# A change to a kernel

A Trainium2 kernel in raw Bass. Each change is traced through the code before it is run; then its result is given, and at the end why.

## The inputs

From the reference program:

~~~python
D_MODEL = 1024
BATCH = 1
SEQ = 512
DEPTH = 2
N_A = DEPTH // 2
N_B = DEPTH - N_A
H_A = 4
DK_A = D_MODEL // H_A
DV_A = 2 * DK_A
WIDTH_A = H_A * DV_A
CHUNK = 128
ROPE_BASE_A = 10000.0
H_B = 16
QK_NOPE = 128
QK_ROPE = 64
V_HEAD = 128
Q_LORA = 768
KV_LORA = 512
WIDTH_B = H_B * V_HEAD
Q_BLOCK = 128
ROPE_BASE_B = 10000.0
IN_A = H_A * DK_A * 2 + WIDTH_A + WIDTH_A
IN_B = Q_LORA + WIDTH_B
DEEPNORM_ALPHA = (2.0 * DEPTH) ** 0.25
DEEPNORM_BETA = (8.0 * DEPTH) ** -0.25
DEPTH_2 = 1
MIX_WIDTH = D_MODEL
POOL_WIDTH = MIX_WIDTH // 2
POOL_WINDOWS = (2, 4, 8, 16)
N_POOL_GROUPS = len(POOL_WINDOWS)
POOL_GROUP = POOL_WIDTH // N_POOL_GROUPS
NA_WIDTH = MIX_WIDTH - POOL_WIDTH
NA_HEAD_DIM = 64
NA_HEADS = NA_WIDTH // NA_HEAD_DIM
GRID_W = 64
WIN_ROWS = 8
WIN_COLS = 16
COL_BLOCK = 16
COL_BAND = 2 * WIN_COLS
N_COL_BLOCKS = GRID_W // COL_BLOCK
D_FF = 4 * D_MODEL
IN_WIDTH = POOL_WIDTH + 3 * NA_WIDTH
EPS = 1e-6
_drawn_inputs = setup_inputs
def setup_inputs(seed=0):
    out = dict(first_inputs(seed))
    for name, value in second_inputs(seed + 1).items():
        if name != "x":
            out[name + "_2"] = value
    return out
def setup_inputs(seed=0):
    import zlib
    import numpy as np
    out = dict(_drawn_inputs(seed))
    spreads = {}
    factors = {'b_q_norm': 8.0,
     'kv_norm': 8.0,
     'norm_mix_g_2': 4.723,
     'norm_mlp_g_2': 3.364,
     'final_g_2': 2.868}
    for name, (base, spread) in spreads.items():
        noise = np.random.default_rng([zlib.crc32(name.encode()), seed]).standard_normal(out[name].shape)
        drawn = base * np.exp(spread * noise) if base else spread * noise
        out[name] = __import__('jax').numpy.asarray(drawn.astype(out[name].dtype))
    for name, factor in factors.items():
        out[name] = (out[name] * factor).astype(out[name].dtype)
    return out
~~~

## The kernel

This version passes the check below. Parts that the changes do not touch are left out, as marked.

~~~python
from collections import namedtuple
from contextlib import ExitStack
import numpy as np
import concourse.bass as bass
from concourse import mybir
F32 = mybir.dt.float32
F32R = mybir.dt.float32r
BF16 = mybir.dt.bfloat16
ALU = mybir.AluOpType
ACT = mybir.ActivationFunctionType
AX = mybir.AxisListType.X
P = 128
SEQ = 512
DM = 1024
TT = SEQ // P
KX = DM // P
# ... lines 17 to 19 left out
MASKED = -1e30
HA, DKA, DVA = 4, 256, 512
VT = DVA // P
HB, NOPE, ROPE, VH = 16, 128, 64, 128
QLORA, KVLORA = 768, 512
KQ, KC = QLORA // P, KVLORA // P
PAIRS = HB // 2
SCALE_B = float(NOPE + ROPE) ** -0.5
# ... lines 28 to 39 left out
PAD = 8
# ... lines 41 to 44 left out
PAN = 2048
QK_REST = 320
# ... lines 47 to 51 left out
WO = L0 + 8
UP = WO + 4
END = UP + 16
# ... lines 55 to 59 left out
PK = 4
# ... lines 61 to 64 left out
AO = Seven(2, 0, 0, END, 0, (8, 8, 8, 8), ((0, 1), (2, 3), (4, 5), (6, 7), (0, 1), (2, 3), (6, 7)))
BO = Seven(2, 14, 14, END + 8, 8, (36, 36, 36, 36), ((2, 3), (4, 5), (6, 7), (0, 1), (2, 3), (4, 5), (6, 7)))
# ... lines 67 to 70 left out
HALF = SEQ // 2
# ... lines 72 to 74 left out
Q_ORDER = (3, 0, 2, 1)
TURNS = [(0, 3), (0, 0), (0, 2), (0, 1), (1, 3), (1, 2), (1, 1), (2, 3), (2, 2), (3, 3)]
# ... lines 77 to 88 stand in the diff
    order = ((0, 0), (0, 1), (1, 0), (1, 1)) if q == 0 else ((0, 0), (1, 0), (0, 1), (1, 1))
    return tuple((q, kk, c) for kk, c in order)
# ... lines 91 to 103 left out
def program(nc, t, out):
    with ExitStack() as ctx:
# ... lines 106 to 126 left out
        with ExitStack() as h:
            vs_a = sb("vs_a", [P, 2, 2, PK, HALF], F32R, h)
# ... lines 129 to 134 left out
        xhi = sb("xhi", [P, KX, SEQ], F32R)
        xlo = sb("xlo", [P, KX, SEQ], F32R)
        with ExitStack() as h:
            vs_b = sb("vs_b", [P, 2, 2, PK, HALF], F32R, h)
        xres = sb("xres", [P, TT, DM])
# ... lines 140 to 147 left out
        oT = sb("oT", [P, HA * VT, SEQ], F32, first_layer)
# ... lines 149 to 152 left out
            v_hi = sb("v_hi", [P, TT, DVA], F32R, h)
# ... lines 154 to 156 left out
            gate = sb("gate", [P, TT, DVA], F32, h)
            s_hi = sb("s_hi", [P, TRI], F32R, h)
            s_lo = sb("s_lo", [P, TRI], F32R, h)
            decay = sb("decay", [P, SEQ], F32, h)
            rope_a = sb("rope_a", [P, 2, SEQ], F32, h)
            work = sb("work", [P, 4, SEQ], F32, h)
            th = sb("th", [P, 2, DVA], F32, h)
# ... lines 164 to 257 left out
        landed = [sem(f"landed{i}") for i in range(2)]
# ... lines 259 to 262 left out
        f_hi = sem("f_hi")
        f_lo = sem("f_lo")
        half_done = sem("half_done")
        aux = {n: sem(f"ld_{n}") for n in ("x", "const", "decay", "kr", "rows", "rows2", "ropeb", "bias",
                                           "edge", "wp", "static", "grow")}
# ... lines 268 to 286 left out
        a_qk = sem("a_qk")
        a_q32 = sem("a_q32")
        a_qkhi = sem("a_qkhi")
        a_qklo = sem("a_qklo")
        a_vhi = sem("a_vhi")
        a_vlo = sem("a_vlo")
        a_s = sem("a_s")
        a_dec = sem("a_dec")
        a_shi = sem("a_shi")
        a_slo = sem("a_slo")
        a_th = sem("a_th")
        a_gt = sem("a_gt")
# ... lines 299 to 301 left out
        a_on = sem("a_on")
        a_m = sem("a_m")
        a_t = sem("a_t")
        a_ot = sem("a_ot")
# ... lines 306 to 327 left out
        b_kr = sem("b_kr")
# ... lines 329 to 335 stand in the diff
        m_q = sem("m_q")
# ... lines 337 to 386 left out
        t_sum = sem("t_sum")
        t_copy = first[3]
# ... lines 389 to 437 left out
        def seven_parts(st, d):
            if st is DN:
                hi, lo = up_set(d + 2)[1:]
            else:
                hi, lo = ((whi[0], wlo[0]), (whi[1], wlo[1]), (whi_a, wlo_a))[d % 3]
# ... lines 443 to 469 left out
        def sum_panel(st, i, g):
            return t["tsum"][st.sums + st.dq * i + g, :, :]
# ... lines 472 to 476 left out
        def parts(p):
            if p in APART:
                return whi_a, wlo_a
# ... lines 480 to 497 stand in the diff
            return pe.matmul(dst, a_lo, b_hi, start=False, stop=stop, skip_group_check=onto)
        block = ctx.enter_context(nc.Block())
        @block.sync
        def _(sp):
            def load(p, width=PAN, n=0):
                if p >= 2:
                    sp.wait_ge(w_lo, 2 * n + 2 * (p - 1))
                sp.dma_start(stage[p % 2][:, 0:width],
                             t["w"][bass.ds(n + p, 1), :, 0:width].rearrange("a p n -> (a p) n")
                             ).then_inc(landed[p % 2], 16)
            xt_view = xres[:, :, :].rearrange("p t (a n) -> p (t a) n", a=2)
            for c, r in enumerate(FIRST_W):
                sp.dma_start(stage[0][:, r], t["w"][0, :, r]).then_inc(first[c] if c < 4 else a_ld[0], 16)
                if c >= 3:
# ... lines 512 to 540 stand in the diff
                    sp.wait_ge(d_tlo, 2 * (st.at + d - 2))
# ... lines 542 to 551 stand in the diff
                seven_load(AO, d)
            for p in range(B0, M0 - 1):
                if p < B0 + 2:
                    sp.wait_ge(d_tlo, 2 * (AO.at + 13 + p - B0))
# ... lines 556 to 641 left out
        def _(pool):
            def split_lo(p, width=PAN, n=0):
                for s in range(2):
                    pool.wait_ge(w_hi, 2 * n + (MORE + 2 * p + s + 1))
                    r = slice(s * width // 2, (s + 1) * width // 2)
                    hi, lo = parts(p)
                    pool.tensor_tensor(lo[:, r], stage[p % 2][:, r], hi[:, r].bitcast(F32), ALU.subtract
                                       ).then_inc(w_lo, 1)
            def add_to_sum(st, i, g, src, copies, sums):
                pool.wait_ge(t_copy, 16 * (copies + 1))
                if sums:
                    pool.wait_ge(t_sum, 16 * sums)
                pool.dma_start(sum_panel(st, i, g), src, accum_op=ALU.add, max_dma_last_dim=8192).then_inc(t_sum, 16)
            def sum_step(st, i, copies, base):
                k, g = divmod(i, st.dq)
                if k == 0:
                    add_to_sum(st, 0, g, block_panel(st, 2, g), copies[0], 0)
                elif k == 1:
                    add_to_sum(st, 2, g, block_panel(st, 3, g), copies[0], 0)
                elif k == 2:
                    add_to_sum(st, 1, g, sum_panel(st, 0, g), copies[1], base + i)
                else:
                    add_to_sum(st, 3, g, sum_panel(st, 1, g), copies[1], base + i)
            def up_sum(k, g):
                pool.wait_ge(t_copy, 16 * ((12, 20)[k] + 1))
                pool.dma_start(t["usum"][k, g, :, :], t["w"][UP + g, :, 0:PAN], accum_op=ALU.add, max_dma_last_dim=8192
                               ).then_inc(t_sum, 16)
            def weights_lo(st, d):
                hi, lo = seven_parts(st, d)
                for b in range(2):
                    r = slice(b * PAN // 2, (b + 1) * PAN // 2)
                    pool.wait_ge(d_thi, 2 * (st.at + d) + b + 1)
                    pool.tensor_tensor(lo[:, r], seven_stage(st, d)[:, r], hi[:, r].bitcast(F32), ALU.subtract
                                       ).then_inc(d_tlo, 1)
            def operand_lo(st, d):
                hi, lo = operand_parts(st, d)
                pool.wait_ge(d_shi, st.op + d + 1)
                pool.tensor_tensor(lo, operand(st, d), hi.bitcast(F32), ALU.subtract).then_inc(d_slo, 1)
            def head_lo(h, j):
                hi, lo = a_parts(h, j)
# ... lines 682 to 709 stand in the diff
                split_lo(p)
# ... lines 711 to 771 left out
        def _(pe):
# ... lines 773 to 850 left out
            def seven(st, d, blocks, dst=None, c0=0, c1=512, start=False):
                s_hi, s_lo = operand_parts(st, d)
                wh, wl = [w.rearrange("p (k n) -> p k n", k=PK) for w in seven_parts(st, d)]
                f, g = divmod(d, st.dq)
                pe.wait_ge(d_slo, st.op + d + 1)
                for kk in range(PK):
                    if kk % 2 == 0:
                        pe.wait_ge(d_tlo, 2 * (st.at + d) + kk // 2 + 1)
                    for a in blocks:
                        r = slice(a * P, (a + 1) * P)
                        to = bank[st.banks[f][a]][:, c0:c1] if dst is None else dst
# ... lines 862 to 872 left out
            A, B, E, O = bank[0:4], bank[4:8], bank[0::2], bank[1::2]
# ... lines 874 to 876 left out
            def head_need(h, j, late):
                if j in BY_POOL:
                    pe.wait_ge(g_plo, 10 * h + 2 * BY_POOL[j] + 1 + late)
                else:
# ... lines 881 to 898 stand in the diff
                x_hi, x_lo = a_operand(j)
                for kk in range(PK):
                    if kk % 2 == 0:
                        head_need(h, j, kk > 0)
                    for a in range(2):
                        r = slice(a * P, (a + 1) * P)
                        last = split_dots(pe, banks[a][:, :], x_hi[:, kk, r], x_lo[:, kk, r], wh[:, kk, :], wl[:, kk, :],
                                          kk == 0 and not onto, kk == PK - 1, onto)
# ... lines 907 to 943 stand in the diff
                        last = split_dots(pe, B[q][:, :], s_hi[:, r], s_lo[:, r], v_hi[:, kt, :], v_lo[:, kt, :],
                                          kt == 0, kt == q)
# ... lines 946 to 955 stand in the diff
                inner(2, (2,))
                pe.wait_ge(a_vlo, 4 * h + 4)
                inner(3, (2, 3))
            def turn_head(h):
                pe.wait_ge(aux["const"], 48)
# ... lines 961 to 965 left out
            wh, wl = panel(A0, KX)
            for k in range(KX):
                c = (0, 1, 2, 2, 3, 3, 4, 4)[k]
                f = [slice(m * P, (m + 1) * P) for m in range(2)]
# ... lines 970 to 998 stand in the diff
            turn_x(xres, n_x, 0, 0)
            seven(AO, 13, (1,)).then_inc(d_pe, 1)
            turn_x(xres, n_x, 0, 1)
# ... lines 1002 to 1009 left out
            for q in range(TT):
                pe.wait_ge(b_clo, q + 1)
                r = slice(q * P, (q + 1) * P)
                for k in range(KX):
                    if q == 0 and k in (0, 3):
                        pe.wait_ge(w_lo, 2 * (M0 - 1) + 1 + (k > 0))
                    if q == 0 and k == KX - 1:
                        pe.wait_ge(b_wl, 8 * HA + 1)
                    wh, wl = ([w[:, k * QK_REST:(k + 1) * QK_REST] for w in parts(M0 - 1)] if k < KX - 1 else
# ... lines 1019 to 1334 left out
        def _(act):
# ... lines 1336 to 1342 left out
            def copy(dst, src, signal, scale=1.0):
                act.activation(dst, src, ACT.Copy, scale=scale).then_inc(signal, 1)
            def operand_hi(st, d):
                f, g = divmod(d, st.dq)
                if d >= 3:
                    act.wait_ge(d_pe, st.op + d - 2)
                if SUM_OF[f] is not None:
                    act.wait_ge(d_sum, st.sums + (2 * UPN + 8 if st is DN else 0) + st.dq * SUM_OF[f] + g + 1)
                copy(operand_parts(st, d)[0], operand(st, d), d_shi)
# ... lines 1352 to 1381 left out
            def copy_b11():
                for g in range(4):
                    act.dma_start(t["usum"][0, g, :, :], t["w"][UP + 4 + g, :, 0:PAN]).then_inc(t_copy, 16)
            def copy_b22():
                for j in range(8):
                    act.dma_start(t["usum"][1, j // 2, :, 1024 * (j % 2):1024 * (j % 2) + 1024].rearrange(
                        "p (a n) -> p a n", a=2),
                        t["w"][UP + 8 + j, :, 0:PAN].rearrange("p (a n) -> p a n", a=2)[:, :, 0:512]).then_inc(t_copy, 16)
# ... lines 1390 to 1472 left out
            for c, r in enumerate(FIRST_W):
                act.wait_ge(first[c] if c < 4 else a_ld[0], 16)
# ... lines 1475 to 1478 left out
            act.wait_ge(f_hi, 5)
            act.sem_inc(g_hi, 2)
            A, B, E, O = bank[0:4], bank[4:8], bank[0::2], bank[1::2]
            X = bank[0:2]
            def head_hi(h, j, ready, count):
                act.wait_ge(*ready)
# ... lines 1485 to 1508 stand in the diff
                    act.wait_ge(a_q32, 4 * h + (m + 1))
# ... lines 1510 to 1565 stand in the diff
                    act.wait_ge(a_on, 4 * h + q + 1)
                    copy(onorm[:, q, :], onorm[:, q, :], a_sc, small[:, 2, q:q + 1])
            def turned_out(h):
                for j in range(VT):
                    act.wait_ge(a_t, 4 * h + j + 1)
                    copy(oT[:, 4 * h + j, :], B[j][:, :], a_ot)
            for h in range(HA):
# ... lines 1573 to 1579 stand in the diff
                if d == 3:
                    turned_out(HA - 1)
                rounded(AO, d)
            act.activation(eps[:, 2:3], eps[:, 0:1], ACT.Sqrt)
            norms(0, ln=0, scratch=gate[:, :, :].rearrange("p (t a) n -> p t (a n)", a=2), round_=1, next_panel=B0,
                  free=d_pe, free1=d_pe, done=AO.at + 13)
            act.wait_ge(n_x, TT)
            act.dma_start(wkr[:, :], t["wkr"]).then_inc(aux["kr"], 16)
# ... lines 1588 to 1594 stand in the diff
                act.activation(c_tok[:, q, :], E[q][:, :], ACT.Square, accum_out=small[:, 3, q:q + 1]
# ... lines 1596 to 1662 left out
                    def tanh(m):
                        act.wait_ge(m_g, c(2, m + 3))
                        act.wait_ge(m_st[m], 32 * it + (16 * s + 16))
                        act.activation(gt[:, m, :], bank[0][:, :], ACT.Tanh, scale=0.5).then_inc(m_th, 1)
# ... lines 1667 to 1924 left out
        def _(dve):
            own = Own(dve, dv)
            def lo_of(dst, src, hi, signal):
                dve.tensor_tensor(dst, src, hi.bitcast(F32), ALU.subtract).then_inc(signal, 1)
# ... lines 1929 to 2189 left out
            A, B, E, O = bank[0:4], bank[4:8], bank[0::2], bank[1::2]
            dve.wait_ge(aux["const"], 48)
# ... lines 2192 to 2198 stand in the diff
                own.mark(dve.tensor_tensor(work[:, 0, :], b0, cos, ALU.mult))
                own.mark(dve.tensor_tensor(work[:, 1, :], b1, sin, ALU.mult))
# ... lines 2201 to 2203 left out
                dve.tensor_tensor(work[:, 0, :], work[:, 0, :], work[:, 1, :], ALU.subtract).then_inc(a_q32, 1)
                dve.tensor_tensor(work[:, 2, :], work[:, 2, :], work[:, 3, :], ALU.add).then_inc(a_q32, 1)
            def rope_lo(h, a):
                for m in range(2):
                    dve.wait_ge(a_qkhi, 4 * h + (2 * a + m + 1))
                    lo_of(qk_lo[:, 2 * a + m, :], work[:, 2 * m, :], qk_hi[:, 2 * a + m, :], a_qklo)
            def head_lo(h, j, b):
# ... lines 2211 to 2217 stand in the diff
                if i == 0:
                    ins = dve.tensor_tensor(x[0], a21, a22, ALU.add)
# ... lines 2220 to 2225 left out
                ins.then_inc(vs_s, 1)
            def operand_sum_lo(i):
                to = (vs_a, vs_a, vs_b, vs_b)[i][:, i % 2]
                src = gate[:, 0:2, :] if i == 2 else gate[:, 2:4, :]
                dve.wait_ge(vs_h, i + 1)
                lo_of(to[:, 1], src.rearrange("p t (a n) -> p (t a) n", a=2), to[:, 0], vs_l)
            def decays(h, i):
# ... lines 2233 to 2248 stand in the diff
                    operand_sum(0)
                    operand_sum(1)
# ... lines 2251 to 2321 stand in the diff
                    dve.wait_ge(a_o, 4 * h + (q + 1))
                    own.mark(dve.bn_stats(stat[:, q, 0, :], B[q][:, :]))
# ... lines 2324 to 2328 left out
                dve.tensor_scalar(small[:, 0, 0:TT], mv[:, :, 1], LN_EPS, 4.0, ALU.add, ALU.mult).then_inc(a_var, 1)
                dve.wait_ge(a_sd, h + 1)
                dve.reciprocal(small[:, 2, 0:TT], small[:, 1, 0:TT])
                dve.wait_ge(a_gt, 4 * h + 4)
                for q in range(TT):
                    dve.scalar_tensor_tensor(out=onorm[:, q, :], in0=B[q][:, :], scalar=mv[:, q, 0:1],
                                             in1=gate[:, q, :], op0=ALU.subtract, op1=ALU.mult).then_inc(a_on, 1)
            for h in range(HA):
# ... lines 2337 to 2346 stand in the diff
            gathers(AO, 0, 13)
            gathers(AO, 0, 14)
            dve.wait_ge(aux["rows"], 16)
# ... lines 2350 to 2357 left out
            dve.wait_ge(aux["ropeb"], 16 * HA + 16)
            def rotate(src, signal):
# ... lines 2360 to 2365 left out
                dve.tensor_tensor(rtmp[:, 0, :], rtmp[:, 0, :], rtmp[:, 1, :], ALU.add).then_inc(signal, 1)
# ... lines 2367 to 2369 left out
            for q in range(TT):
# ... lines 2371 to 2374 left out
                dve.tensor_scalar(small[:, 0, 4 + q:5 + q], small[:, 0, 4 + q:5 + q], 1.0 / QLORA, RMS_EPS, ALU.mult,
                                  ALU.add).then_inc(b_qms, 1)
# ... lines 2377 to 2381 left out
                dve.tensor_scalar(q_tok[:, q, 512:768], E[q][:, 0:256], small[:, 2, 4 + q:5 + q], None, ALU.mult
                                  ).then_inc(b_qtl, 1)
# ... lines 2384 to 2390 stand in the diff
            dve.wait_ge(b_krhi, 2 * HA + 1)
# ... lines 2392 to 2396 left out
            def pairs(it, last=False):
                for s in range(2):
# ... lines 2399 to 2417 left out
                    def softmax(e):
                        for i, q in enumerate(Q_ORDER):
# ... lines 2420 to 2422 left out
                            dve.tensor_tensor_reduce(bank[4 + q][:, 0:w], bank[4 + q][:, 0:w], mask[:, SEQ - w:],
                                                     scale=-SCALE_B, scalar=-MASKED, op0=ALU.add, op1=ALU.min,
# ... lines 2425 to 2437 left out
                    def gates(m):
                        dve.wait_ge(m_th, c(2, m + 1))
                        dve.scalar_tensor_tensor(out=gt[:, m, :], in0=gt[:, m, :], scalar=1.0, in1=bank[0][:, :],
                                                 op0=ALU.add, op1=ALU.mult).then_inc(m_gt, 1)
# ... lines 2442 to 2706 left out
    both = np.concatenate([b22, b21], 2).reshape(8, 2, P, 1024).transpose(0, 2, 1, 3).reshape(8, P, PAN)
# ... lines 2708 to 2711 left out
    at = 0
# ... lines 2713 to 2772 left out
~~~

## The check

Each version is built for the chip and then run in the instruction-level simulator with its race detector on. The run must end, and the outputs must be finite and agree with the reference within bounds. A version can fail by a data race, a semaphore race, a deadlock, NaN or inf, wrong values, a read of memory that it has not written, or a refusal by the build. The simulator fills memory that was never written with NaN and refuses most reads of bytes that still belong to an earlier tile.

## Change 1, to the kernel above

~~~diff
--- before.py
+++ after.py
@@ -77,12 +77,14 @@
 TRI = 1280
 LAST = ((0, 0), (1, 0), (0, 1), (2, 0), (2, 1), (3, 0), (3, 1))
 SPLITS = 9
-A_PANEL = (0, 1, 2, None, None, None, 5, 3, None)
-BY_POOL = {0: 0, 1: 1, 2: 2, 6: 3, 7: 4}
-BY_DVE = {3: 0, 4: 1, 5: 2, 8: 3}
+AQ, A_B11, AK, A_B21, A_B22, A_T1, A_T2, A_T3, A_T4 = range(9)
+A_B12 = 9
+A_PANEL = {AQ: 0, AK: 1, A_B11: 2, A_B21: 3, A_B12: 4, A_B22: 5}
+BY_POOL = {AQ: 0, A_B11: 1, AK: 2, A_B21: 3, A_B22: 4}
+BY_DVE = {A_T1: 0, A_T2: 1, A_T3: 2, A_T4: 3}
 S_ORDER = (3, 2, 1, 0)
 MORE = 2 * (SPLITS * HA - B0)
-LANDED = (16 * 2 * HA, 16 * 3 * HA)
+LANDED = (16 * 2 * HA, 16 * 2 * HA)
 def products(q, j):
     if (q, j) == (0, 1):
         return ((0, 0, 0), (0, 0, 1), (1, 0, 0), (0, 1, 0), (0, 1, 1), (1, 1, 0), (1, 0, 1), (1, 1, 1))
@@ -329,7 +331,7 @@
         b_kr32 = sem("b_kr32")
         b_krhi = sem("b_krhi")
         b_krlo = sem("b_krlo")
-        a_ld = (*landed, aux["ropeb"])
+        a_ld = (*landed, aux["ropeb"], aux["kr"])
         g_hi, g_plo, g_dlo, g_sum = w_hi, w_lo, b_wl, f_lo
         a_sc, a_c, a_k1 = zeros, b_kr, b_krhi
         vs_s, vs_h, vs_l = b_w, b_cms, b_crs
@@ -480,18 +482,22 @@
             i = (p + sum(p > b for b in APART)) % 2
             return whi[i], wlo[i]
         a_stage = (stage[0][:, 0:PAN], stage[1][:, 0:PAN], oT[:, 12:16, :].rearrange("p a n -> p (a n)"))
-        A_STAGE = (0, 1, 2, 2, 2, 1, 0, 1, 2)
+        A_STAGE = {AQ: 0, A_B22: 0, AK: 1, A_B12: 1, A_T3: 1, A_B11: 2, A_T1: 2, A_T2: 2, A_T4: 2, A_B21: 3}
         kept1 = grow[:, :].rearrange("p (a n) -> p a n", a=2)
         xt_k = xres[:, :, :].rearrange("p t (a n) -> p (t a) n", a=2)
+        def a_staged(h, j):
+            if j == A_B21:
+                return (oT[:, 8:12, :] if h == 0 else gate[:, :, :]).rearrange("p a n -> p (a n)")
+            return a_stage[A_STAGE[j]]
         def a_parts(h, j):
             i = (SPLITS * h + j) % 2
             return whi[i][:, 0:PAN], wlo[i][:, 0:PAN]
         def a_operand(j):
             h, t = slice(0, HALF), slice(HALF, SEQ)
-            return {2: (xhi[:, 0:4, h], xlo[:, 0:4, h]), 3: (vs_a[:, 0, 0], vs_a[:, 0, 1]),
-                    4: (vs_a[:, 1, 0], vs_a[:, 1, 1]), 5: (vs_b[:, 0, 0], vs_b[:, 0, 1]),
-                    6: (vs_b[:, 1, 0], vs_b[:, 1, 1]), 7: (xhi[:, 4:8, h], xlo[:, 4:8, h]),
-                    8: (xhi[:, 4:8, t], xlo[:, 4:8, t])}[j]
+            return {A_B11: (xhi[:, 0:4, h], xlo[:, 0:4, h]), A_T1: (vs_a[:, 0, 0], vs_a[:, 0, 1]),
+                    A_T2: (vs_a[:, 1, 0], vs_a[:, 1, 1]), A_T3: (vs_b[:, 0, 0], vs_b[:, 0, 1]),
+                    A_B22: (vs_b[:, 1, 0], vs_b[:, 1, 1]), A_B21: (xhi[:, 4:8, h], xlo[:, 4:8, h]),
+                    A_T4: (xhi[:, 4:8, t], xlo[:, 4:8, t])}[j]
         def split_dots(pe, dst, a_hi, a_lo, b_hi, b_lo, start, stop, onto=False):
             pe.matmul(dst, a_hi, b_hi, start=start, stop=False, skip_group_check=onto)
             pe.matmul(dst, a_hi, b_lo, start=False, stop=False, skip_group_check=onto)
@@ -512,29 +518,30 @@
                     x = FIRST_X[c]
                     sp.dma_start(xt_view[:, x, :], t["xT"][:, x, :]).then_inc(xt_ld[c], 16)
             def head_load(h, j):
-                p = 6 * h + (4 if j == 3 else A_PANEL[j])
-                i = 1 if j == 3 else A_STAGE[j]
-                sp.dma_start(a_stage[i], t["w"][p, :, 0:PAN]).then_inc(a_ld[i], 16)
+                sp.dma_start(a_staged(h, j), t["w"][6 * h + A_PANEL[j], :, 0:PAN]).then_inc(a_ld[A_STAGE[j]], 16)
             for h in range(HA):
-                if h:
-                    sp.wait_ge(g_plo, 10 * h - 2)
-                    head_load(h, 0)
-                    sp.wait_ge(g_plo, 10 * h)
-                    sp.wait_ge(g_sum, 3 + 4 * h)
-                head_load(h, 1)
-                if h:
-                    sp.wait_ge(g_dlo, 8 * h)
-                head_load(h, 2)
                 if h == 0:
+                    head_load(h, A_B11)
                     sp.dma_start(rope_a[:, :, :], t["rope_a"]).then_inc(aux["const"], 16)
                     sp.dma_start(ident[:, :], t["ident"]).then_inc(aux["const"], 16)
+                    head_load(h, AK)
                     sp.dma_start(cols[:, :], t["cols"]).then_inc(aux["const"], 16)
+                    head_load(h, A_B21)
+                else:
+                    sp.wait_ge(g_plo, 10 * h)
+                    sp.wait_ge(g_sum, 3 + 4 * h - 1)
+                    head_load(h, AQ)
+                    sp.wait_ge(g_dlo, 8 * h - 2)
+                    head_load(h, AK)
+                    sp.wait_ge(g_dlo, 8 * h)
+                    head_load(h, A_B11)
                 sp.wait_ge(g_plo, 10 * h + 2)
-                head_load(h, 6)
-                sp.wait_ge(g_plo, 10 * h + 4)
-                head_load(h, 3)
-                sp.wait_ge(g_dlo, 8 * h + 6)
-                head_load(h, 7)
+                head_load(h, A_B22)
+                if h:
+                    sp.wait_ge(a_on, 4 * h)
+                    head_load(h, A_B21)
+                sp.wait_ge(g_plo, 10 * h + 6)
+                head_load(h, A_B12)
             def seven_load(st, d):
                 f, g = divmod(d, st.dq)
                 if d >= 3:
@@ -542,10 +549,10 @@
                 if g == 0 and SUMMED[f] is not None:
                     sp.wait_ge(t_sum, 16 * st.ready[SUMMED[f]])
                 sp.dma_start(seven_stage(st, d)[:, 0:PAN], seven_panel(st, f, g)).then_inc(d_ld[(st.at + d) % 3], 16)
-            sp.wait_ge(g_plo, 10 * HA - 2)
+            sp.wait_ge(g_plo, 10 * HA)
+            sp.wait_ge(g_sum, 3 + 4 * HA - 1)
             seven_load(AO, 0)
-            sp.wait_ge(g_plo, 10 * HA)
-            sp.wait_ge(g_sum, 3 + 4 * HA)
+            sp.wait_ge(g_dlo, 8 * HA - 2)
             seven_load(AO, 1)
             sp.wait_ge(a_m, 7 * HA)
             for d in range(2, 14):
@@ -682,28 +689,34 @@
                 for b in range(2):
                     r = slice(b * PAN // 2, (b + 1) * PAN // 2)
                     pool.wait_ge(g_hi, 2 * (SPLITS * h + j) + b + 1)
-                    pool.tensor_tensor(lo[:, r], a_stage[A_STAGE[j]][:, r], hi[:, r].bitcast(F32), ALU.subtract
+                    pool.tensor_tensor(lo[:, r], a_staged(h, j)[:, r], hi[:, r].bitcast(F32), ALU.subtract
                                        ).then_inc(g_plo, 1)
             for c, r in enumerate(FIRST_W):
                 pool.wait_ge(f_hi, c + 1)
                 pool.tensor_tensor(wlo[0][:, r], stage[0][:, r], whi[0][:, r].bitcast(F32), ALU.subtract
                                    ).then_inc(g_plo if c >= 3 else f_lo, 1)
-            at = 0
             for h in range(HA):
                 for j in BY_POOL:
-                    if (h, j) == (0, 0):
+                    if (h, j) == (0, AQ):
                         continue
                     head_lo(h, j)
-                    at += 1
-                    if 6 <= at < 10 or 11 <= at < 15:
-                        sum_step(AO, at - 6 if at < 10 else at - 7, (4, 8), 0)
-                    elif 16 <= at < 20:
-                        up_sum(0, at - 16)
+                    if (h, j) == (1, A_B22):
+                        for i in range(4):
+                            sum_step(AO, i, (4, 8), 0)
+                    elif (h, j) == (2, A_B22):
+                        for i in range(2):
+                            add_to_sum(AO, 1, i, sum_panel(AO, 0, i), 8, 4)
+                    elif (h, j) == (3, A_B11):
+                        for i in range(2):
+                            add_to_sum(AO, 3, i, sum_panel(AO, 1, i), 8, 6)
+                    elif (h, j) == (3, A_B22):
+                        for g in range(4):
+                            up_sum(0, g)
             pool.wait_ge(g_plo, 10 * HA)
             pool.sem_inc(w_lo, 2 * B0 - 10 * HA)
-            weights_lo(AO, 0)
             operand_lo(AO, 0)
             operand_lo(AO, 1)
+            weights_lo(AO, 0)
             weights_lo(AO, 1)
             pool.wait_ge(w_lo, 2 * (B0 + 1))
             for p in range(B0 + 1, M0 - 1):
@@ -881,18 +894,15 @@
                     pe.wait_ge(g_dlo, 8 * h + 2 * BY_DVE[j] + 1 + late)
             def turned_product(h, j):
                 wh, wl = [w.rearrange("p (k n) -> p k n", k=KX) for w in a_parts(h, j)]
-                if h:
-                    if j == 0:
-                        pe.wait_ge(a_vlo, 4 * h - 2)
-                    else:
-                        pe.wait_ge(a_c, 10 * h)
+                if h and j == AK:
+                    pe.wait_ge(a_ot, 4 * h - 2)
                 for m in range(2):
                     c = slice(m * P, (m + 1) * P)
                     for k in range(KX):
                         if m == 0 and k in (0, KX // 2):
                             head_need(h, j, k > 0)
-                        last = split_dots(pe, A[2 * j + m][:, :], wh[:, k, c], wl[:, k, c], xhi[:, k, :], xlo[:, k, :],
-                                          k == 0, k == KX - 1)
+                        last = split_dots(pe, (W if j == AQ else Y)[m][:, :], wh[:, k, c], wl[:, k, c], xhi[:, k, :],
+                                          xlo[:, k, :], k == 0, k == KX - 1)
                     last.then_inc(a_qk, 1)
             def block_product(h, j, banks, onto=False):
                 wh, wl = [w.rearrange("p (k n) -> p k n", k=PK) for w in a_parts(h, j)]
@@ -907,37 +917,33 @@
                 last.then_inc(a_m, 1)
             X, W, Y, Z = bank[0:2], bank[2:4], bank[4:6], bank[6:8]
             def head(h):
-                pe.wait_ge(a_q32, 4 * h + 2)
-                block_product(h, 2, X)
-                if h == 0:
-                    pe.wait_ge(vs_l, 1)
-                else:
+                if h:
+                    pe.wait_ge(a_c, 12 * h)
+                block_product(h, A_B11, X)
+                turned_product(h, AK)
+                pe.wait_ge(a_k1, 2 * h + 2)
+                block_product(h, A_B21, X, True)
+                pe.wait_ge(a_qklo, 4 * h + 4)
+                if h:
                     pe.wait_ge(a_ot, 4 * h)
-                block_product(h, 3, Z)
-                pe.wait_ge(a_qklo, 4 * h + 4)
                 for kt in S_ORDER:
                     for d in range(2):
                         r = slice(kt * P, (kt + 1) * P)
-                        to = (W + Y)[kt][:, 0:SEQ - kt * P]
+                        to = (W + Z)[kt][:, 0:SEQ - kt * P]
                         last = split_dots(pe, to, qk_hi[:, 2 + d, r], qk_lo[:, 2 + d, r],
                                           qk_hi[:, d, kt * P:], qk_lo[:, d, kt * P:], d == 0, d == 1)
                     last.then_inc(a_s, 1)
-                pe.wait_ge(a_dec, 4 * h + 2)
-                if h == 0:
-                    pe.wait_ge(vs_l, 2)
-                block_product(h, 4, Y)
-                pe.wait_ge(a_dec, 4 * h + 4)
-                if h == 0:
-                    pe.wait_ge(vs_l, 3)
-                block_product(h, 5, W)
-                pe.wait_ge(a_c, 10 * h + 4)
+                pe.wait_ge(a_vlo, 4 * h + 2)
                 if h == 0:
                     pe.wait_ge(vs_l, 4)
-                block_product(h, 6, Z)
-                pe.wait_ge(a_k1, 2 * h + 2)
-                block_product(h, 7, X, True)
-                pe.wait_ge(a_c, 10 * h + 6)
-                block_product(h, 8, W, True)
+                block_product(h, A_B22, X)
+                block_product(h, A_T1, Y)
+                pe.wait_ge(a_dec, 4 * h + 2)
+                block_product(h, A_T2, Z)
+                pe.wait_ge(a_dec, 4 * h + 4)
+                block_product(h, A_T3, W)
+                pe.wait_ge(a_c, 12 * h + 6)
+                block_product(h, A_T4, X)
                 def inner(q, kts):
                     for kt in kts:
                         r = slice(KT_AT[kt] + (q - kt) * P, KT_AT[kt] + (q - kt + 1) * P)
@@ -946,10 +952,8 @@
                     if kt == q:
                         last.then_inc(a_o, 1)
                 pe.wait_ge(a_slo, 4 * h + 4)
-                pe.wait_ge(a_vlo, 4 * h + 2)
                 inner(0, (0,))
                 inner(1, (0, 1))
-                pe.wait_ge(a_c, 10 * h + 8)
                 inner(2, (0, 1))
                 inner(3, (0, 1))
                 pe.wait_ge(a_vlo, 4 * h + 3)
@@ -970,29 +974,30 @@
                 pe.wait_ge(f_hi, c + 1)
                 pe.wait_ge(xt_hi, k + 1)
                 for m in range(2):
-                    pe.matmul(A[m][:, :], wh[:, k, f[m]], xhi[:, k, :], start=k == 0, stop=False)
+                    pe.matmul(W[m][:, :], wh[:, k, f[m]], xhi[:, k, :], start=k == 0, stop=False)
                 pe.wait_ge(g_plo if c >= 3 else f_lo, c - 2 if c >= 3 else c + 1)
                 for m in range(2):
-                    pe.matmul(A[m][:, :], wl[:, k, f[m]], xhi[:, k, :], start=False, stop=False)
+                    pe.matmul(W[m][:, :], wl[:, k, f[m]], xhi[:, k, :], start=False, stop=False)
                 pe.wait_ge(xt_lo, k + 1)
                 for m in range(2):
-                    last = pe.matmul(A[m][:, :], wh[:, k, f[m]], xlo[:, k, :], start=False, stop=k == KX - 1)
+                    last = pe.matmul(W[m][:, :], wh[:, k, f[m]], xlo[:, k, :], start=False, stop=k == KX - 1)
                     if k == KX - 1:
                         last.then_inc(a_qk, 1)
-            turned_product(0, 1)
             for h in range(HA):
                 head(h)
                 if h + 1 < HA:
-                    turned_product(h + 1, 0)
+                    pe.wait_ge(a_c, 12 * h + 10)
+                    turned_product(h + 1, AQ)
                     turn_head(h)
-                    turned_product(h + 1, 1)
             for d in range(13):
                 f, g = divmod(d, AO.dq)
                 if d == 2:
                     turn_head(HA - 1)
-                if g == 0 and f < 4:
-                    pe.wait_ge(a_vlo if f < 2 else a_ot, 4 * HA - 2 + 2 * (f % 2))
-                elif g == 0:
+                if d == 0:
+                    pe.wait_ge(a_c, 12 * HA)
+                elif g == 0 and f in (2, 3):
+                    pe.wait_ge(a_ot, 4 * HA - 2 + 2 * (f % 2))
+                elif g == 0 and f > 3:
                     seven_free(0, f, 8)
                 seven(AO, d, (0, 1)).then_inc(d_pe, 1)
             seven(AO, 13, (0,)).then_inc(d_end, 1)
@@ -1485,24 +1490,18 @@
                 act.wait_ge(*count)
                 for b in range(2):
                     r = slice(b * PAN // 2, (b + 1) * PAN // 2)
-                    copy(a_parts(h, j)[0][:, r], a_stage[A_STAGE[j]][:, r], g_hi)
+                    copy(a_parts(h, j)[0][:, r], a_staged(h, j)[:, r], g_hi)
             def operand_sum_hi(i, after):
                 act.wait_ge(vs_s, i + 1)
                 act.wait_ge(*after)
                 src = gate[:, 0:2, :] if i == 2 else gate[:, 2:4, :]
                 copy((vs_a, vs_a, vs_b, vs_b)[i][:, i % 2, 0], src.rearrange("p t (a n) -> p (t a) n", a=2), vs_h)
-            head_hi(0, 1, (a_ld[1], 16), (f_hi, 5))
+            head_hi(0, A_B11, (a_ld[2], 16), (f_hi, 5))
             def head(h):
                 act.wait_ge(a_dec, 4 * h)
                 act.dma_start(decay[:, :], t["decay"][bass.ds(h, 1), :, :].rearrange("a p n -> (a p) n")
                               ).then_inc(aux["decay"], 16)
-                if h == 2:
-                    act.wait_ge(t_copy, 16 * 9)
-                    copy_b11()
-                elif h == 3:
-                    act.wait_ge(t_copy, 16 * 13)
-                    copy_b22()
-                head_hi(h, 2, (a_ld[2], 16 * h + 16), (a_qk, 4 * h + 2))
+                head_hi(h, AK, (a_ld[1], 32 * h + 16), (a_qk, 4 * h + 2))
                 if h:
                     turned_out(h - 1)
                 for m in range(2):
@@ -1510,56 +1509,63 @@
                     copy(qk_hi[:, m, :], work[:, m % 2 * 2, :], a_qkhi)
                 if h == 0:
                     operand_sum_hi(0, (vs_s, 1))
-                head_hi(h, 3, (g_sum, 3 + 4 * h + 1), (a_qk, 4 * h + 4))
+                for a in range(2):
+                    act.wait_ge(a_m, 7 * h + 1)
+                    copy(kept1[:, a, :], X[a][:, :], a_k1)
+                head_hi(h, A_B21, (a_ld[3], 16 * h + 16), (a_m, 7 * h + 1))
                 if h == 0:
                     operand_sum_hi(1, (vs_s, 3))
                     operand_sum_hi(2, (vs_s, 3))
-                for a in range(2):
-                    act.wait_ge(a_m, 7 * h + 1)
-                    copy(kept1[:, a, :], X[a][:, :], a_k1)
+                    operand_sum_hi(3, (vs_s, 4))
+                head_hi(h, A_B22, (a_ld[0], 32 * h + 32), (a_qk, 4 * h + 4))
                 for m in range(2, 4):
                     act.wait_ge(a_q32, 4 * h + (m + 1))
                     copy(qk_hi[:, m, :], work[:, m % 2 * 2, :], a_qkhi)
-                if h == 0:
-                    operand_sum_hi(3, (vs_s, 4))
-                head_hi(h, 4, (g_sum, 3 + 4 * h + 3), (a_m, 7 * h + 1))
-                head_hi(h, 5, (g_sum, 3 + 4 * h + 2), (a_m, 7 * h + 2))
+                for q in range(2):
+                    act.wait_ge(a_m, 7 * h + 2)
+                    copy(v_hi[:, q, :], X[q][:, :], a_vhi)
+                head_hi(h, A_T1, (g_sum, 3 + 4 * h + 1), (a_m, 7 * h + 2))
                 for i, kt in enumerate(S_ORDER):
                     act.wait_ge(a_dec, 4 * h + i + 1)
                     copy(s_hi[:, KT_AT[kt]:KT_AT[kt] + SEQ - kt * P], work[:, kt, 0:SEQ - kt * P], a_shi)
-                head_hi(h, 6, (a_ld[0], 32 * h + 32), (a_m, 7 * h + 3))
-                head_hi(h, 7, (a_ld[1], 48 * h + 48), (a_m, 7 * h + 4))
-                def tanh(q, i):
-                    act.wait_ge(a_c, 10 * h + (7, 8, 5, 6)[q])
-                    if i >= 2:
-                        act.wait_ge(a_gt, 4 * h + i - 1)
-                    act.activation(th[:, i % 2, :], gate[:, q, :], ACT.Tanh, scale=0.5).then_inc(a_th, 1)
-                tanh(2, 0)
-                tanh(3, 1)
-                head_hi(h, 8, (g_sum, 3 + 4 * h + 4), (a_m, 7 * h + 5))
-                tanh(0, 2)
-                tanh(1, 3)
+                head_hi(h, A_T2, (g_sum, 3 + 4 * h + 3), (a_m, 7 * h + 3))
                 if h == 1:
                     act.wait_ge(t_copy, 16 * 5)
                     copy_blocks(AO, 1, 3)
-                for q in range(2):
+                elif h == 2:
+                    act.wait_ge(t_copy, 16 * 9)
+                    copy_b11()
+                elif h == 3:
+                    act.wait_ge(t_copy, 16 * 13)
+                    copy_b22()
+                    act.wait_ge(a_ot, 4 * h)
+                    operand_hi(AO, 0)
+                    operand_hi(AO, 1)
+                head_hi(h, A_T3, (g_sum, 3 + 4 * h + 2), (a_m, 7 * h + 4))
+                head_hi(h, A_T4, (g_sum, 3 + 4 * h + 4), (a_m, 7 * h + 5))
+                def tanh(q):
+                    act.wait_ge(a_c, 12 * h + (5, 6, 9, 10)[q])
+                    if q >= 2:
+                        act.wait_ge(a_gt, 4 * h + q - 1)
+                    act.activation(th[:, q % 2, :], gate[:, q, :], ACT.Tanh, scale=0.5).then_inc(a_th, 1)
+                tanh(0)
+                tanh(1)
+                if h + 1 < HA:
+                    head_hi(h + 1, AQ, (a_ld[0], 32 * h + 48), (a_m, 7 * h + 6))
+                else:
                     act.wait_ge(a_m, 7 * h + 6)
-                    copy(v_hi[:, q, :], X[q][:, :], a_vhi)
-                if h + 1 < HA:
-                    head_hi(h + 1, 0, (a_ld[0], 32 * h + 48), (a_m, 7 * h + 6))
-                else:
                     weights_hi(AO, 0)
+                    act.dma_start(xres[:, :, :], t["x"]).then_inc(aux["x"], 16)
+                tanh(2)
+                tanh(3)
                 for q in range(2, TT):
-                    act.wait_ge(a_c, 10 * h + 7 + q)
+                    act.wait_ge(a_c, 12 * h + 9 + q)
                     copy(v_hi[:, q, :], kept1[:, q - 2, :], a_vhi)
                 if h + 1 < HA:
-                    head_hi(h + 1, 1, (a_ld[1], 48 * h + 64), (a_m, 7 * h + 7))
+                    head_hi(h + 1, A_B11, (a_ld[2], 16 * h + 32), (a_m, 7 * h + 7))
                 else:
                     act.wait_ge(a_m, 7 * HA)
                     weights_hi(AO, 1)
-                    act.wait_ge(a_ot, 4 * h)
-                    operand_hi(AO, 0)
-                    operand_hi(AO, 1)
                 act.wait_ge(a_var, h + 1)
                 act.activation(small[:, 1, 0:TT], small[:, 0, 0:TT], ACT.Sqrt).then_inc(a_sd, 1)
                 for q in range(TT):
@@ -1573,7 +1579,6 @@
                 head(h)
                 if h == 0:
                     copy_blocks(AO, 0, 2)
-            act.dma_start(xres[:, :, :], t["x"]).then_inc(aux["x"], 16)
             act.wait_ge(a_o, 4 * HA)
             act.dma_start(rows[:, :, :], t["ln"][0]).then_inc(aux["rows"], 16)
             for d in range(2, 14):
@@ -1588,7 +1593,7 @@
             act.dma_start(mask[:, :], t["mask"]).then_inc(aux["kr"], 16)
             act.dma_start(rope_b[:, :, :], t["rope_b"]).then_inc(aux["ropeb"], 16)
             split_hi(B0 + 2, d_pe, AO.at + 14)
-            act.wait_ge(aux["kr"], 32)
+            act.wait_ge(aux["kr"], 16 * HA + 32)
             copy(wkr_hi[:, :], wkr[:, :], b_w)
             for q in range(TT):
                 act.wait_ge(b_c, q + 1)
@@ -2192,7 +2197,7 @@
             cos, sin = rope_a[:, 0, :], rope_a[:, 1, :]
             X, W, Y, Z = bank[0:2], bank[2:4], bank[4:6], bank[6:8]
             def rope(h, a):
-                b0, b1 = A[2 * a][:, :], A[2 * a + 1][:, :]
+                b0, b1 = [b[:, :] for b in (W, Y)[a]]
                 dve.wait_ge(a_qk, 4 * h + (2 * a + 2))
                 if a:
                     dve.wait_ge(a_qklo, 4 * h + 2)
@@ -2211,7 +2216,7 @@
                 hi, lo = a_parts(h, j)
                 r = slice(b * PAN // 2, (b + 1) * PAN // 2)
                 dve.wait_ge(g_hi, 2 * (SPLITS * h + j) + b + 1)
-                lo_of(lo[:, r], a_stage[A_STAGE[j]][:, r], hi[:, r], g_dlo)
+                lo_of(lo[:, r], a_staged(h, j)[:, r], hi[:, r], g_dlo)
             def operand_sum(i):
                 x = [gate[:, 2 * k:2 * k + 2, :].rearrange("p t (a n) -> p (t a) n", a=2) for k in (1, 0)]
                 a11, a12, a21, a22 = (xt_k[:, k:k + 4, r] for r in (slice(0, HALF), slice(HALF, SEQ)) for k in (0, 4))
@@ -2233,16 +2238,26 @@
                 kt = S_ORDER[i]
                 w = SEQ - kt * P
                 dve.wait_ge(a_s, 4 * h + i + 1)
-                dve.tensor_tensor(work[:, kt, 0:w], (W + Y)[kt][:, 0:w], decay[:, 0:w], ALU.mult).then_inc(a_dec, 1)
+                dve.tensor_tensor(work[:, kt, 0:w], (W + Z)[kt][:, 0:w], decay[:, 0:w], ALU.mult).then_inc(a_dec, 1)
             def head(h):
                 s0, s1, s2 = a_stage[2], a_stage[1], a_stage[0]
-                def gates(q, i):
-                    dve.wait_ge(a_th, 4 * h + i + 1)
-                    dve.scalar_tensor_tensor(out=gate[:, q, :], in0=th[:, i % 2, :], scalar=1.0, in1=gate[:, q, :],
+                def gates(q):
+                    dve.wait_ge(a_th, 4 * h + q + 1)
+                    dve.scalar_tensor_tensor(out=gate[:, q, :], in0=th[:, q % 2, :], scalar=1.0, in1=gate[:, q, :],
                                              op0=ALU.add, op1=ALU.mult).then_inc(a_gt, 1)
                 def v_low(q, src):
                     dve.wait_ge(a_vhi, 4 * h + q + 1)
                     lo_of(v_lo[:, q, :], src, v_hi[:, q, :], a_vlo)
+                def t1():
+                    dve.wait_ge(a_ld[1], 32 * h + 32)
+                    dve.wait_ge(g_plo, 10 * h + 4)
+                    dve.tensor_tensor(s0, s1, s0, ALU.subtract).then_inc(g_sum, 1)
+                def t3():
+                    dve.wait_ge(a_ld[0], 32 * h + 32)
+                    dve.tensor_tensor(s1, s2, s1, ALU.subtract).then_inc(g_sum, 1)
+                def both(j):
+                    for b in range(2):
+                        head_lo(h, j, b)
                 rope(h, 0)
                 rope_lo(h, 0)
                 if h == 0:
@@ -2251,71 +2266,66 @@
                     operand_sum_lo(0)
                     dve.wait_ge(vs_s, 1)
                     operand_sum(2)
-                dve.wait_ge(a_ld[1], 48 * h + 32)
-                dve.wait_ge(g_plo, 10 * h + 6)
-                dve.tensor_tensor(s0, s1, s0, ALU.subtract).then_inc(g_sum, 1)
-                dve.wait_ge(a_ld[0], 32 * h + 32)
-                dve.tensor_tensor(s1, s2, s1, ALU.subtract).then_inc(g_sum, 1)
-                dve.wait_ge(g_sum, 3 + 4 * h + 1)
-                for b in range(2):
-                    head_lo(h, 3, b)
-                if h == 0:
                     operand_sum_lo(1)
                     dve.wait_ge(vs_s, 3)
                     operand_sum(3)
+                    operand_sum_lo(2)
+                t1()
+                if h:
+                    t3()
                 rope(h, 1)
                 rope_lo(h, 1)
                 if h == 0:
-                    operand_sum_lo(2)
-                dve.tensor_tensor(s0, s2, s0, ALU.subtract).then_inc(g_sum, 1)
+                    operand_sum_lo(3)
+                for q in range(2):
+                    v_low(q, X[q][:, :])
+                if h == 0:
+                    t3()
                 dve.wait_ge(aux["decay"], 16 * h + 16)
                 dve.wait_ge(a_qklo, 4 * h + 4)
-                decays(h, 0)
-                decays(h, 1)
-                dve.wait_ge(g_sum, 3 + 4 * h + 3)
-                head_lo(h, 4, 0)
-                decays(h, 2)
-                head_lo(h, 4, 1)
-                decays(h, 3)
-                for b in range(2):
-                    head_lo(h, 5, b)
-                if h == 0:
-                    operand_sum_lo(3)
+                for i in range(TT):
+                    decays(h, i)
+                both(A_T1)
+                dve.wait_ge(g_dlo, 8 * h + 2)
+                dve.tensor_tensor(s0, s2, s0, ALU.subtract).then_inc(g_sum, 1)
                 for i, kt in enumerate(S_ORDER):
                     w = SEQ - kt * P
                     dve.wait_ge(a_shi, 4 * h + i + 1)
                     lo_of(s_lo[:, KT_AT[kt]:KT_AT[kt] + w], work[:, kt, 0:w], s_hi[:, KT_AT[kt]:KT_AT[kt] + w], a_slo)
+                dve.wait_ge(g_sum, 3 + 4 * h + 3)
+                both(A_T2)
+                dve.wait_ge(a_ld[3], 16 * h + 16)
+                dve.wait_ge(g_dlo, 8 * h + 4)
+                dve.tensor_tensor(s0, a_staged(h, A_B21), s0, ALU.subtract).then_inc(g_sum, 1)
+                both(A_T3)
                 dve.wait_ge(a_k1, 2 * h + 2)
-                dve.wait_ge(a_m, 7 * h + 3)
-                for a in range(2):
-                    dve.tensor_tensor(kept1[:, a, :], kept1[:, a, :], Y[a][:, :], ALU.add).then_inc(a_c, 1)
-                for a in range(2):
-                    dve.wait_ge(a_c, 10 * h + a + 1)
-                    dve.tensor_tensor(gate[:, a, :], kept1[:, a, :], Z[a][:, :], ALU.add).then_inc(a_c, 1)
-                dve.wait_ge(a_ld[1], 48 * h + 48)
-                dve.tensor_tensor(s0, s1, s0, ALU.subtract).then_inc(g_sum, 1)
-                dve.wait_ge(a_m, 7 * h + 4)
-                for a in range(2):
-                    dve.wait_ge(a_c, 10 * h + a + 3)
-                    dve.tensor_tensor(gate[:, 2 + a, :], gate[:, a, :], W[a][:, :], ALU.add).then_inc(a_c, 1)
-                gates(2, 0)
-                gates(3, 1)
                 dve.wait_ge(a_m, 7 * h + 5)
                 for a in range(2):
-                    dve.tensor_tensor(gate[:, a, :], gate[:, a, :], Z[a][:, :], ALU.add).then_inc(a_c, 1)
+                    dve.tensor_tensor(kept1[:, a, :], kept1[:, a, :], Z[a][:, :], ALU.add).then_inc(a_c, 1)
+                for a in range(2):
+                    dve.wait_ge(a_c, 12 * h + a + 1)
+                    dve.tensor_tensor(gate[:, 2 + a, :], kept1[:, a, :], Y[a][:, :], ALU.add).then_inc(a_c, 1)
+                for a in range(2):
+                    dve.wait_ge(a_c, 12 * h + a + 3)
+                    dve.tensor_tensor(gate[:, a, :], gate[:, 2 + a, :], X[a][:, :], ALU.add).then_inc(a_c, 1)
                 dve.wait_ge(g_sum, 3 + 4 * h + 4)
-                for b in range(2):
-                    head_lo(h, 8, b)
-                gates(0, 2)
-                gates(1, 3)
-                for q in range(2):
-                    v_low(q, X[q][:, :])
+                both(A_T4)
+                dve.wait_ge(a_m, 7 * h + 6)
+                for a in range(2):
+                    dve.tensor_tensor(kept1[:, a, :], kept1[:, a, :], W[a][:, :], ALU.add).then_inc(a_c, 1)
+                for a in range(2):
+                    dve.tensor_tensor(gate[:, 2 + a, :], gate[:, 2 + a, :], W[a][:, :], ALU.add).then_inc(a_c, 1)
+                gates(0)
+                gates(1)
                 dve.wait_ge(a_m, 7 * h + 7)
                 for a in range(2):
-                    dve.tensor_tensor(kept1[:, a, :], kept1[:, a, :], W[a][:, :], ALU.add).then_inc(a_c, 1)
+                    dve.wait_ge(a_c, 12 * h + a + 7)
+                    dve.tensor_tensor(kept1[:, a, :], kept1[:, a, :], X[a][:, :], ALU.add).then_inc(a_c, 1)
                 for q in range(2, TT):
-                    dve.wait_ge(a_c, 10 * h + 7 + q)
+                    dve.wait_ge(a_c, 12 * h + 9 + q)
                     v_low(q, kept1[:, q - 2, :])
+                gates(2)
+                gates(3)
                 if h == HA - 1:
                     combine(AO, 2)
                 for q in range(TT):
@@ -2337,10 +2347,10 @@
                 head(h)
             dve.wait_ge(d_slo, AO.at + 2)
             dve.wait_ge(d_tlo, 2 * (AO.at + 2))
-            dve.wait_ge(aux["x"], 16)
             for d in range(2, 13):
                 if d == 4:
                     dve.wait_ge(a_ot, 4 * HA)
+                    dve.wait_ge(aux["x"], 16)
                 gathers(AO, 0, d)
                 remainders(AO, d)
             remainders(AO, 13)
@@ -2384,7 +2394,7 @@
             for j in range(KQ):
                 dve.wait_ge(b_qhi, j + 1)
                 lo_scaled(ql_lo[:, j, :], bank[j][:, :], cols[:, COL_QG + j:COL_QG + j + 1], ql_hi[:, j, :], b_qlo)
-            dve.wait_ge(b_kr, 10 * HA + 1)
+            dve.wait_ge(b_kr, 12 * HA + 1)
             rotate(bank[7][:, :], b_kr32)
             dve.wait_ge(b_kr32, 1)
             dve.tensor_copy(kr_hi[:, :], rtmp[:, 0, :]).then_inc(b_krhi, 1)
~~~

### Trace

Step 1. The diff in order.
- Constants: splits renamed AQ..T4 (0..8), B12 is load 9; `A_PANEL`, `BY_POOL`, `BY_DVE` and `LANDED` change.
- `a_ld` gains `aux["kr"]`. B21 is staged in `oT[:, 8:12]` for head 0 and in `gate` afterwards.
- SP: new load order and new waits on `g_plo`, `g_sum`, `g_dlo`, `a_on`; seven_load 0 and 1 wait differently.
- Pool: the DRAM sums are regrouped and the operand_lo calls precede weights_lo.
- PE: AQ goes to W, AK to Y, S to W+Z; B11+B21, then B22, then T4 in X; T1 Y, T2 Z, T3 W.
- ACT: new order, the xres load and operand_hi move earlier, the `kr` wait becomes `16 * HA + 32`.
- DVE: the differences move among the other work, 12 `a_c` increments per head, the `aux["x"]` wait moves to d == 4.

Step 2. Do the weight slots rotate safely? ACT order is B11, AK, B21, B22, T1, T2, T3, T4, AQ', B11', indices 1..10, so `2 * (SPLITS * h + j)` counts `g_hi` in order. Each needs the product two before. AK waits a_qk 4h+2 (AQ); B21 a_m 7h+1; B22 a_qk 4h+4; T1..T4 a_m 7h+2..7h+5; AQ' 7h+6; B11' 7h+7. PE issues B11, B21, B22, T1, T2, T3, T4, so these counts name the right products. A product has waited for its low half, so the low-half writer is finished too.

Step 3. Stage slots. Pool counts AQ 2, B11 4, AK 6, B21 8, B22 10, matching `10 * h + 2 * BY_POOL[j] + 1 + late`. B22 overwrites AQ after g_plo 10h+2; B12 overwrites AK after 10h+6. The T1 difference overwrites B11 in s0 after `dve.wait_ge(g_plo, 10 * h + 4)`. T2 waits g_dlo 8h+2, so T1's splits are done; T4 waits 8h+4. Increments are T1, T3, T2, T4 in head 0 and later heads alike, and ACT waits 1, 3, 2, 4 for T1, T2, T3, T4. The AQ reload for head 1 waits g_plo 10 and g_sum 6: B22 is split and T3 and T2 have read it. AK waits g_dlo 6 (T3 split), B11 g_dlo 8 (T4 split). Every reader named here is covered.

Step 4. Landing counts. a_ld[0]: AQ 32h+16, B22 32h+32, AQ' 32h+48. a_ld[1]: AK +16, B12 +32. a_ld[2]: 16h+16, totalling 64, and rope_b is awaited at 80. a_ld[3]: 16h+16, totalling 64, then wkr and mask make 96, the new wait. Each head load on one semaphore follows consumption of the previous one, which respects the Trainium skill's DMA warning about two in-flight transfers sharing a count.

Step 5. Does B21 in `gate` collide with gate values? For h=1 SP waits `a_on, 4`, after all four onorm reads. The first new gate write waits a_m 7h+5, after the B21 product, whose g_plo wait covers ACT and Pool; DVE's own T4 read comes before the kept1+Z additions, whose increments the gate write awaits (`dve.wait_ge(a_c, 12 * h + a + 1)`). In head 0 the gate holds operand sums, and B21 is in oT 8:12, first written by turned_out(2). No overlap.

Step 6. Operand sums of head 0. DVE does lo(1), sum(3), lo(2), later lo(3). lo(1) waits vs_h 2, so sum(3) may replace that data. xres follows vs_b's released context; both are 16 KiB and apparently share space. hi(2) waits vs_s 3 and fills bytes below 8 KiB, while sum(3) needs a12 in rows 4..7 from 8 KiB up. hi(3) waits vs_s 4. PE's vs_l 4 precedes every product using these.

Step 7. PSUM and algebra. X holds B11; ACT keeps it (a_k1), B21 adds, giving v 0..1. B22 overwrites X after a_vlo 4h+2. T1 in Y follows a_qklo 4h+4, T2 in Z follows a_dec 4h+2 (kt 3, 2), T3 in W a_dec 4h+4. DVE forms kept1+Z, +Y into gate 2+a, +X into gate a: counts 2, 4, 6. PE waits 12h+6 before T4 takes X. Then kept1+W (8), gate+W (10), kept1+X (12). T4 is B21 - T2, so the addition has the right sign. The kept1+W and gate+W reads are covered, because the waits up to 12h+4 retire earlier writes in order. inner writes Y and Z after both were read. AQ' takes W only after 12h+10.

Step 8. Borders between heads. AK in Y waits a_ot 4h-2, turned_out's j 0 and 1; S in Z waits a_ot 4h. B11 in X waits 12h. AO starts after 12*HA, so banks 0..3 are free; f 2 and 3 keep the a_ot waits. These bank-level waits prevent the collisions the Trainium skill describes for PSUM.

Step 9. A cycle? Take h=1. PE's AQ needs ACT's AQ hi, loaded after head 0's B22 split. ACT does AK hi and then turned_out(0), while PE can do B11 and AK. B12 waits a_on 4, which DVE finished in head 0; that needed a_sd, after B11' hi, whose load precedes the a_on wait. DVE t1, t3, rope, v_low: ACT supplies v_hi after B22 hi and a_m 9. PE's S needs a_qklo 8, decays follow, then T1. At h=3 ACT's t_copy 13 comes from head 2 and a_ot 12 from its own turned_out(2). No cycle.

Step 10. Pool sums. (1,B22) runs four independent adds after t_copy 5. (2,B22) waits t_copy 9 and t_sum 64, so all level-one sums have landed. (3,B11) waits t_sum 96, both level-two sums. up_sum waits t_copy 13, and copy_b22 is issued only after 13 is met. Might up_sum increments reach SP's 128 before sum 8 lands? up_sum has no t_sum wait on either side of the diff, so the change neither adds nor orders that; the printed lines do not settle it.

Step 11. The xres load is issued in head 3 after a_m 27, when T3 and B22, the vs_b readers, are complete; T4 reads xhi. DVE now meets aux x at d == 4. Do gathers 2 or 3 touch xres? Their body is left out.

Step 12. operand_hi(AO, 0) and (1) move ahead of T3 hi, with a_m only at 24 known. They read finished oT heads, and a_ot 12 is held. Their destinations, operand_parts, are left out. If those shared bytes with vs_a, T1 and T2 reads would race; no printed line shows it. Pool's operand_lo before weights_lo waits only on d_shi.

Step 13. AO loads: stage 0 waits g_plo 40 and g_sum 18, covering B22's split, T3 and T2; stage 1 waits g_dlo 30, T3's split. `b_kr, 12 * HA + 1` matches 48 plus one.

Step 14. Every printed slot, bank and count closes. The riskiest new access is B21's DMA into gate, closed by `sp.wait_ge(a_on, 4 * h)` and the a_m 7h+5 wait. The remaining doubt is the unseen operand_parts placement and the early gathers. The forecast is a pass.

Verdict before the run: it passes the check (chance of passing: 73 in 100).

### Result

The version failed with a semaphore race.

~~~text
SemaphoreRace: SP (I-115) waits for semaphore $244 t_sum >= 128, which can be met by Pool (I-657) (incremented it to 128) and also by Pool (I-657) (incremented it to 128), Pool (I-671) (incremented it to 144), Pool (I-673) (incremented it to 160), Pool (I-677) (incremented it to 192): on hardware the wait may pass after either.
~~~

## Trying a fix

Step 10 raised this. I-657 is the eighth AO sum, the last `add_to_sum(AO, 3, ...)`, reaching 128. I-671, I-673 and I-677 are `up_sum` transfers reaching 144, 160 and 192. They start unordered behind I-657, so their increments can meet SP's 128. Pool must wait for 128 first.

~~~diff
--- before.py
+++ after.py
@@ -711,4 +711,5 @@
                             add_to_sum(AO, 3, i, sum_panel(AO, 1, i), 8, 6)
                     elif (h, j) == (3, A_B22):
+                        pool.wait_ge(t_sum, 16 * 8)
                         for g in range(4):
                             up_sum(0, g)
~~~

Four level-one sums, two level-two sums and the two `add_to_sum(AO, 3, ...)` sums make exactly 128, and no `up_sum` is issued before the new wait, so later increments follow every increment that SP counts. The sums depend only on copies and sums already awaited, so no cycle appears. The waits at 64 and 96 already separate the levels. The remaining risk is a hidden second fault, in the left-out operand_parts placement, the early gathers or the moved xres load. Chance of passing: 72 in 100.

The patched version passed the check.

The run bears out the forecast: with Pool held at 128, the race on `t_sum` is gone and no hidden second fault shows in the check; the patched version was not run on a chip. The patch cures the fault. It gives up the overlap between the last AO sums and the `up_sum` transfers, and Pool's later instructions stand behind the new wait too until the eighth sum has landed. No part of the change is taken back.

## Why change 1 failed

An increment that a wait does not count is safe when it is ordered after that wait, or after all the increments that the wait counted. The check's message applies this rule, and the Trainium skill's DMA page supports it: issue order is not completion order, and two transfers in flight that share a semaphore can fill each other's count. `up_sum` waits only `t_copy`, which says nothing about the accumulates.

On a chip SP could load a sum panel before its accumulate lands, giving stale weights (not run).

The first kernel has the same waitless `up_sum`. Its last sum came in head 2 (`at` 14) and its first `up_sum` at `at` 16.

The trace in hindsight. Step 10 reached the right place and asked the right question, "Might up_sum increments reach SP's 128 before sum 8 lands?", then dropped it with "the printed lines do not settle it". They did: `up_sum` shows one wait, on `t_copy`; on `t_sum` the last two sums wait for 96 only; and issue order on Pool does not order when DMAs complete.

The remark that the change "neither adds nor orders that" gave the point too little weight. The diff moves the last two sums from head 2 into head 3, close to the head's `up_sum` calls, so the unordered stretch had to be judged afresh.

Step 4 applied the shared-count warning to the landing semaphores alone, and step 14's "Every printed slot, bank and count closes" passed over the question that step 10 had left open.

To carry over. When DMAs share one semaphore, check for each waited total that every increment beyond it is ordered after that wait or after all the increments that the wait counts. A wait on that total or a chain through other semaphores can give this order; Pool's issue order alone does not, and neither does a wait on a semaphore that says nothing about those increments.
